# A change to a kernel

A Trainium2 kernel in Tile. Each change is traced through the code before it is run; then its result is given, and at the end why.

## The inputs

From the reference program:

~~~python
D_MODEL = 1024
BATCH = 1
SEQ = 256
DEPTH = 1
CTX_LEN = 256
GRID_W = 64
EPS = 1e-6
ATT_HEADS = 8
ATT_KV_HEADS = 2
ATT_GROUP = ATT_HEADS // ATT_KV_HEADS
HEAD_DIM = 128
ROPE_PAIRS_PER_AXIS = HEAD_DIM // 4
ROPE_THETA = 10000.0
Q_BLOCK = 128
GLA_HEADS = 4
GLA_DK = 64
GLA_DV = 128
GLA_RANK = 16
GLA_TAU = 16.0
GLA_CHUNK = 64
HY_WIDTH = 512
HY_ORDER = 2
HY_BANDS = 16
HY_EMB = 1 + 2 * HY_BANDS
HY_FFN = 64
HY_DECAY_SLOW = -math.log(1e-2) / 1.5
HY_DECAY_FAST = -math.log(1e-2) / 0.3
N_EXPERTS = 16
N_GROUPS = 4
EXPERTS_PER_GROUP = N_EXPERTS // N_GROUPS
TOP_K = 2
D_EXPERT = 512
N_BRANCH = 3
ATT_Q_W = ATT_HEADS * HEAD_DIM
ATT_KV_W = ATT_KV_HEADS * HEAD_DIM
GLA_K_W = GLA_HEADS * GLA_DK
GLA_V_W = GLA_HEADS * GLA_DV
KV_SPLITS = (ATT_KV_W, ATT_KV_W, GLA_K_W, GLA_V_W, 2 * GLA_RANK)
REST_SPLITS = (ATT_Q_W, GLA_K_W, GLA_V_W, 3 * HY_WIDTH, N_BRANCH * D_MODEL)
N_KV_COLS = sum(KV_SPLITS)
N_IN = N_KV_COLS + sum(REST_SPLITS)
DEPTH_2 = 2
PLE_DIM = 256
def setup_inputs(seed=0):
    out = dict(first_inputs(seed))
    for name, value in second_inputs(seed + 1).items():
        if name != "x":
            out[name + "_2"] = value
    return out
def setup_inputs(seed=0):
    import zlib
    import numpy as np
    out = dict(_drawn_inputs(seed))
    spreads = {}
    factors = {'q_norm_g': 8.0,
     'k_norm_g': 8.0,
     'gla_ba': 8.0,
     'gla_norm_g': 5.134,
     'hy_conv_b': 4.454,
     'hy_pos_b1': 8.0,
     'hy_sin_freq': 8.0,
     'hy_pos_b2': 5.719,
     'hy_decay': 2.85,
     'ab_q_norm_2': 8.0,
     'ab_kv_norm_2': 8.0,
     'c_subln_2': 8.0,
     'ffn_conv_b_2': 8.0}
    for name, (base, spread) in spreads.items():
        noise = np.random.default_rng([zlib.crc32(name.encode()), seed]).standard_normal(out[name].shape)
        drawn = base * np.exp(spread * noise) if base else spread * noise
        out[name] = jnp.asarray(drawn.astype(out[name].dtype))
    for name, factor in factors.items():
        out[name] = (out[name] * factor).astype(out[name].dtype)
    return out
~~~

## The kernel

This version passes the check below. Parts that the changes do not touch are left out, as marked.

~~~python
import math
from contextlib import ExitStack
import numpy as np
import concourse.bass as bass
import concourse.tile as tile
from concourse import mybir
F32 = mybir.dt.float32
F32R = mybir.dt.float32r
I32 = mybir.dt.int32
AF = mybir.ActivationFunctionType
OP = mybir.AluOpType
AX = mybir.AxisListType.X
PSUM = bass.MemoryType.PSUM
N = 256
D = 1024
CAP = 64
N_EXP = 16
ALPHA = 4 ** 0.25
# ... lines 19 to 31 stand in the diff
    s = np.arange(128)[:, None]
    t = np.arange(128)[None, :]
    same = (s // 64) == (t // 64)
    sixteenth = f32(1 / 16)
    one = {}
    one["ident"] = np.eye(128)
    one["incl_f"] = (s <= t) & same
    one["incl_b"] = (s >= t) & same
    one["suf_f"] = (s > t) & same
    one["suf_b"] = (s < t) & same
    one["low"] = s > t
    one["up"] = s < t
    one["ones"] = np.ones((128, 128))
    one["pick"] = np.tile(s % 32 == 0, (1, 128))
    one["ind"] = (np.arange(128)[:, None] // 64) == np.arange(2)[None, :]
# ... lines 47 to 53 stand in the diff
    inv = (f32(10000.0) ** (-np.arange(32, dtype=f32) / f32(32))).astype(f32)
    ang = np.concatenate([(tok // 64).astype(f32)[:, None] * inv, (tok % 64).astype(f32)[:, None] * inv], 1)
    cos, sin = np.cos(ang), np.sin(ang)
    c2 = np.concatenate([cos, cos], 1).reshape(2, 128, 128)
    s2 = np.concatenate([-sin, sin], 1).reshape(2, 128, 128)
    one["cos2"] = c2.transpose(1, 0, 2).reshape(128, 256)
    one["sin2"] = s2.transpose(1, 0, 2).reshape(128, 256)
# ... lines 61 to 65 left out
    one["fwd"] = fwd.transpose(1, 0, 2).reshape(128, 1024)
# ... lines 67 to 71 left out
    one["inv"] = inv_t.transpose(1, 0, 2).reshape(128, 1024)
    tf = np.arange(256, dtype=f32)
# ... lines 74 to 78 left out
    one["zt"] = zt
    for nm, rot in (("invf_a", 16), ("invf_b", 32)):
        e = np.arange(0, rot, 2, dtype=f32) / f32(rot)
        one[nm] = np.tile((f32(1) / (f32(500000.0) ** e).astype(f32)).astype(f32)[None, :], (128, 1))
# ... lines 83 to 87 left out
    one["lnc"] = lnc.transpose(1, 0, 2).reshape(128, 512)
    cols, groups, at, n = {}, {}, [], 0
    for g, names in CGROUPS.items():
        start = n
        for k in names.split():
            v = np.asarray(one[k], dtype=f32)
            cols[k] = (g, slice(n - start, n - start + v.shape[1]))
            at.append(v)
# ... lines 96 to 106 left out
def lay_out(I):
# ... lines 108 to 112 left out
    eo = np.concatenate([np.arange(0, 128, 2), np.arange(1, 128, 2)])
# ... lines 114 to 127 left out
    wg, wu, wd = (I["moe_w_" + k][0] for k in ("gate", "up", "down"))
    out["moe_gu"] = np.concatenate([pack(np.concatenate([wg[e], wu[e]], 1), 2, 1024) for e in range(N_EXP)], 0)
    out["moe_down"] = np.concatenate([pack(wd[e], 2, 1024) for e in range(N_EXP)], 0)
# ... lines 131 to 159 left out
    out["par"] = np.ascontiguousarray(np.concatenate([par[k] for k, _ in PAR], 1))
# ... lines 161 to 166 left out
    og = np.concatenate([np.arange(1, 128, 2), np.arange(0, 128, 2)])
# ... lines 168 to 191 left out
def stream_order():
    o = []
    def add(name, lo, hi, kt, cols, cut="k"):
        for i in range(lo, hi):
            o.append((name, i, kt, cols, cut))
# ... lines 197 to 203 left out
    for b in range(3):
# ... lines 205 to 210 left out
                add("w_gog", 0, 2, 4, 512)
        if b == 0:
            add("w_hyu", 0, 6, 8, 256, "c")
            add("w_br_att", 0, 4, 8, 256, "c")
        else:
            for j in range(2):
                add("w_br_gla" if b == 1 else "w_br_hy", j, j + 1, 4, 512, "c")
# ... lines 218 to 228 stand in the diff
    add("ab_kv", 0, 1, 2, 1024)
    add("ab_out", 0, 4, 2, 1024, "c")
    for i in range(2):
        if i:
            for n in range(4):
                add("c_qk", 2 * n, 2 * n + 2, 4, 512)
                add("c_v", n, n + 1, 8, 256)
            add("c_out", 0, 4, 2, 1024, "c")
        add(f"ple_proj{i}", 0, 1, 2, 1024)
        for j in range(11):
            add(f"ffn_gate{i}", j, j + 1, 8, 256, "c")
            add(f"ffn_up{i}", j, j + 1, 8, 256, "c")
            if j in range(1, 9):
                add(f"ffn_down{i}", j - 1, j, 2, 1024)
# ... lines 243 to 249 stand in the diff
AHEAD = {None: 3}
NEAR = 4
class Clocked:
    now = {"P": 0.0, "S": 0.0, "V": 0.0}
    there, last, table = {}, 0.0, None
    def __init__(self, engine, kind):
        self.engine, self.kind = engine, kind
    def __getattr__(self, name):
# ... lines 258 to 260 left out
        def call(*args, **kw):
# ... lines 262 to 267 left out
            else:
# ... lines 269 to 271 left out
                if k == "S" and args[2] not in (Clocked.table, AF.Copy, AF.Identity, AF.Square, AF.Abs):
# ... lines 273 to 285 left out
class Side:
    def __init__(self):
        self.jobs = []
    def add(self, gen):
        self.jobs.append([gen, max(Clocked.now["S"], Clocked.now["V"]) + 0.15])
        return gen
    def step(self):
# ... lines 293 to 295 left out
        if wait is self:
            self.jobs.pop(0)
# ... lines 298 to 301 left out
    def tick(self):
        if self.jobs and Clocked.now["P"] >= self.jobs[0][1]:
            self.step()
    def finish(self, g):
        while any(j[0] is g for j in self.jobs):
            self.step()
def program(ctx, tc, A, out, dump=None):
# ... lines 309 to 311 left out
    sb = ctx.enter_context(tc.tile_pool(name="sb", bufs=1))
    pp = ctx.enter_context(tc.tile_pool(name="pp", bufs=8, space=PSUM))
    V, S, G, P = nc.vector, nc.scalar, nc.gpsimd, nc.tensor
    V, S, P = Clocked(V, "V"), Clocked(S, "S"), Clocked(P, "P")
    Clocked.now.update(P=0.0, S=0.0, V=0.0)
    Clocked.there.clear()
    uid = [0]
    def T(shape, name, dt=F32, tag=None):
        n = 4
        for s in shape[1:]:
            n *= s
        if tag is None:
            for t, lim in (("us", 128), ("uh", 512), ("u1", 1024), ("u2", 2048), ("u4", 4096), ("u8", 8192)):
                if n <= lim:
                    tag = t
                    break
        uid[0] += 1
        t = sb.tile(list(shape), dt, tag=tag, bufs=BUFS.get(tag, 1), name=f"{name}{uid[0]}")
        return t
    def T2(shape, name):
        n = 4 * math.prod(shape[1:])
        if n > 4096:
            return T(shape, name + "H", F32R), T(shape, name + "L", F32R)
        t = T([shape[0], 2, *shape[1:]], name, F32R)
        return t[:, 0], t[:, 1]
    def PS(name="ps"):
        uid[0] += 1
        t = pp.tile([128, 512], F32, tag="ps", bufs=8, name=f"{name}{uid[0]}")
        return t
    def mm3(ps, aH, aL, bH, bL, start, stop):
        P.matmul(ps, aH, bH, start=start, stop=False)
        P.matmul(ps, aH, bL, start=False, stop=False)
        P.matmul(ps, aL, bH, start=False, stop=stop)
    def split(h, l, src):
        S.activation(h, src, AF.Copy)
        V.tensor_tensor(l, src, h, op=OP.subtract)
    def bcast(ap, cols):
        return bass.AP(tensor=ap.tensor, offset=ap.offset, ap=[[0, 128], [1, cols]])
    def rsqrt(v, n, tag="us"):
# ... lines 351 to 353 left out
        for _ in range(3):
# ... lines 355 to 358 left out
    def rsqrt1(v, eps):
        w, y, a = (T([128, 1], "rs") for _ in range(3))
        V.tensor_scalar(w, v, eps, -0.5, op0=OP.add, op1=OP.mult)
        V.tensor_scalar(y.bitcast(I32), w.bitcast(I32), -0.5, 519526879.0, op0=OP.mult, op1=OP.add)
        for _ in range(3):
# ... lines 364 to 367 left out
    pieces = [(i, u) for i, o in enumerate(order) for u in range(PIECES.get(o[4], 1))]
    raws, halves = {}, {}
    pos = {"raw": 0, "split": 0, "take": 0}
    def load(depth=None):
        at = order[pieces[min(pos["take"], len(pieces) - 1)][0]][0]
        while pos["raw"] < len(order):
            i = pos["raw"]
            name, b, kt, cols, _ = order[i]
            if len(raws) >= (depth or (RAW_MOE if at[:3] == name[:3] == "moe" else RAW.get(at, RAW[None]))):
                break
            t = T([128, kt, cols], "raw", tag="u8")
# ... lines 379 to 381 left out
    def stream(depth=0):
        load()
        here = pieces[min(pos["take"], len(pieces) - 1)][0]
        depth = depth or AHEAD.get(order[here][0], AHEAD[None])
        while pos["split"] < len(pieces) and len(halves) <= depth:
            i, u = pieces[pos["split"]]
# ... lines 388 to 390 left out
            if cut is not None:
# ... lines 392 to 399 left out
                halves[i, u] = T2(list(w.shape), "w")
                split(*halves[i, u], w)
                if u == n - 1:
                    raws.pop(i)
                    load()
            pos["split"] += 1
    def take(name, b, u=0):
        i, v = pieces[pos["take"]]
        assert order[i][:2] == (name, b) and u == v, (order[i], v, name, b, u)
        stream()
        pos["take"] += 1
        return halves.pop((i, u)) if order[i][4] is not None else raws.pop(i)
    side = Side()
    def lin_tok(name, first, nk, xs, mts, cols, evac, sub=None, cut=2, hold=0, ready=None):
        ps = {m: PS() for m in mts}
        at, n, kept = 0, nk * cut, []
        def go(m, w, at, last):
# ... lines 417 to 423 left out
            side.tick()
        for i in range(n):
            w = take(name, first + i // cut, i % cut)
# ... lines 427 to 430 left out
            if i < hold:
                kept.append((w, at))
# ... lines 433 to 440 left out
    def lin_two(name, xs, evac, ready):
        ps = {(n, m): PS() for n in range(2) for m in range(2)}
        for part in ((0, 1, 2, 3, 4, 5), (6, 7)):
            kept = []
            for m in range(2):
                for j, i in enumerate(part):
                    n, u = divmod(i, 4)
                    if m == 0:
                        kept.append(take(name, 2 * n + u // 2, u % 2))
# ... lines 450 to 463 left out
    def feat_block(name, b, x, per=1):
        for u in range(2):
            wh, wl = take(name, b, u)
            for j in range(per):
# ... lines 468 to 471 left out
                side.tick()
                if g % 2:
                    yield ps
    cg = {}
    def load_consts(g, eng):
        sp = CSPAN[g]
        t = T([128, sp.stop - sp.start], "c_" + g, tag="c_base" if g == "base" else None)
        eng.dma_start(t, A["cdata"][:, sp])
        cg[g] = t
    def C(name):
        g, sl = CCOLS[name]
        return cg[g][:, sl]
    par = T([128, NPAR], "par", tag="par")
    S.dma_start(par, A["par"])
    load_consts("base", S)
    load_consts("zt", S)
    xc = []
    for name in ("x", "ctx"):
        t = T([128, 2, D], name)
        nc.sync.dma_start(t, A[name].rearrange("(m p) d -> p m d", p=128))
        xc.append(t)
    load_consts("fwd", S)
# ... lines 494 to 502 left out
    ident = C("ident")
# ... lines 504 to 513 left out
        V.tensor_scalar(k, k, magic, None, op0=OP.subtract)
# ... lines 515 to 519 left out
    def hy_filters():
# ... lines 521 to 533 left out
        hid = None
        for i, w in enumerate((w1, w2)):
# ... lines 536 to 542 left out
            hid = T([64, 256], "hid")
# ... lines 544 to 574 left out
        ps = PS()
# ... lines 576 to 604 left out
        for w, src, base in ((0, E_, 0), (1, O_, 256)):
# ... lines 606 to 625 left out
    for i, src in enumerate(xc):
# ... lines 627 to 632 left out
    for i, src in enumerate(xc):
# ... lines 634 to 637 left out
    for src in xc:
# ... lines 639 to 694 left out
    def attention():
# ... lines 696 to 719 left out
        for m in range(2):
            src = aq[:, m].rearrange("p (h d) -> p h d", h=8)
# ... lines 722 to 740 left out
        for m in range(4):
            src = kv[:, m, :256].rearrange("p (h d) -> p h d", h=2)
# ... lines 743 to 779 left out
        def turn(h):
            pt = pts[h] = T([128, 4, 2, 128], "pT")
            for m in range(2):
                ps = PS()
                e, _ = probs.pop((h, m))
# ... lines 785 to 827 left out
    ps = PS()
# ... lines 829 to 832 left out
    def gla():
        load_consts("gla", S)
        gain = T([128, 128], "gain", tag="uh")
        S.dma_start(gain, bcast(A["gla_g"], 128))
        wa = T([33, 512], "wa", tag="u2")
# ... lines 838 to 843 left out
        yield 6.0
        las = T([128, 2, 2, 512], "la")
        for i in (2, 3, 0, 1):
# ... lines 847 to 853 left out
            if i == 3:
                yield
        la, cla = las[:, 0], las[:, 1]
        yield
        kw = T([128, 2, 512], "kw")
        for i in range(2):
            ps = PS()
            P.matmul(ps[:, :256], C("low"), cla[:, i, :256], start=True, stop=i == 1)
            if i == 0:
                P.matmul(ps[:, :256], C("ones16"), cla[:, 1, :256], start=False, stop=True)
            P.matmul(ps[:, 256:], C("up"), cla[:, i, 256:], start=True, stop=i == 0)
            if i == 1:
                P.matmul(ps[:, 256:], C("ones16"), cla[:, 0, 256:], start=False, stop=True)
# ... lines 867 to 869 left out
        ps = PS()
        for i in range(2):
            for dp in range(4):
                c = (i * 4 + dp) * 2
                P.matmul(ps[:, c:c + 2], la[:, i, dp * 128:dp * 128 + 128], C("ind"), start=True, stop=True)
        dec = T([128, 2, 4, 2], "gdec")
        S.activation(dec.rearrange("p i d c -> p (i d c)"), ps[:, :16], AF.Exp)
        yield
        states = {}
        for d in range(2):
# ... lines 880 to 886 left out
            S.activation(Sf.rearrange("p a c -> p (a c)"), ps, AF.Copy)
        attb = T([128, 2, 4, 128], "att")
        V.memset(attb, 0.0)
        yield
# ... lines 891 to 895 left out
        def direction(d):
            w = "fb"[d]
            for i in ((0, 1), (1, 0))[d]:
                cols = slice(d * 256, d * 256 + 256)
                ps = PS()
                P.matmul(ps[:, :256], C("incl_" + w), la[:, i, cols], start=True, stop=True)
                P.matmul(ps[:, 256:], C("suf_" + w), la[:, i, cols], start=True, stop=True)
# ... lines 903 to 911 left out
                yield
                ps = PS()
                for z in range(2):
                    for p in range(2):
                        P.transpose(ps[:, (2 * z + p) * 128:(2 * z + p) * 128 + 128], qk[:, z, p * 128:p * 128 + 128], ident)
                qkT = T([128, 2, 2, 128], "qkT")
                S.activation(qkT.rearrange("p z a t -> p (z a t)"), ps, AF.Copy)
# ... lines 919 to 928 left out
                yield
# ... lines 930 to 937 left out
                for n, r in enumerate(order):
# ... lines 939 to 945 left out
                    yield
# ... lines 947 to 956 left out
        while both:
            both = [g for g in both if next(g, g) is not g]
            yield
        while "gog" not in st:
            yield
# ... lines 962 to 965 left out
        yH, yL = T2([128, 4, 256], "yg")
        st["ygla"] = (yH, yL)
        ys = []
        for h in range(2):
# ... lines 970 to 980 left out
            ys.append(y)
        yield
        for h2 in range(2):
            ps = PS()
            for a in range(2):
                for i in range(2):
                    P.transpose(ps[:, a * 256 + i * 128:a * 256 + i * 128 + 128], ys[a][:, 2 * i + h2], ident)
            split(yH[:, 2 * h2:2 * h2 + 2], yL[:, 2 * h2:2 * h2 + 2], ps.rearrange("p (a t) -> p a t", a=2))
        dump("yglaH", yH)
        dump("yglaL", yL)
    glj = gla()
    def gate_cols():
        gog = T([128, 2, 512], "gog")
        lin_tok("w_gog", 0, 2, xs_of(hs[0]), range(2), 512, lambda m, ps: S.activation(gog[:, m], ps, AF.Copy))
        st["gog"] = gog
    def hyena_cols():
# ... lines 997 to 999 left out
        for b in range(6):
# ... lines 1001 to 1008 left out
            side.tick()
        st["uc"] = uc
    def hyena():
        while "uc" not in st:
            yield
        load_consts("fwd", S)
        load_consts("inv", S)
        yield 6.0
        fH, fL = T2([128, 2, 512], "fwd")
        split(fH, fL, C("fwd").rearrange("p (m f) -> p m f", m=2))
        invH, invL = T2([128, 4, 256], "inv")
        split(invH, invL, C("inv").rearrange("p (k t) -> p k t", k=4))
        zH, zL = T2([128, 2, 512], "z")
        x1 = T([128, 2, 512], "x1t")
        for m in range(2):
            ps = PS()
            for c in range(4):
                P.transpose(ps[:, c * 128:c * 128 + 128], st["uc"][2][:, c, m * 128:m * 128 + 128], ident)
            split(zH[:, m], zL[:, m], ps)
            ps = PS()
            for c in range(4):
                P.transpose(ps[:, c * 128:c * 128 + 128], st["uc"][0][:, c, m * 128:m * 128 + 128], ident)
            S.activation(x1[:, m], ps, AF.Copy)
        yield
        for o in range(2):
            YH, YL = T2([128, 4, 512], "Y")
            sp = st["spec"][o]
            sC, sD = sp[:, 0], sp[:, 1]
            for ft in range(2):
# ... lines 1038 to 1052 left out
                split(YH[:, ft], YL[:, ft], a)
                split(YH[:, 2 + ft], YL[:, 2 + ft], c)
                yield
            if o == 0:
                zH, zL = T2([128, 2, 512], "z")
                for m in range(2):
# ... lines 1059 to 1064 left out
                    split(zH[:, m], zL[:, m], z)
                yield
            else:
                yH, yL = T2([128, 4, 256], "yh")
                st["yhy"] = (yH, yL)
                for c2 in range(2):
# ... lines 1071 to 1074 left out
                            mm3(ps[:, a * 256:a * 256 + 256], YH[:, k, c], YL[:, k, c], invH[:, k], invL[:, k], k == 0, k == 3)
                    y = T([128, 2, 256], "yt")
                    V.tensor_tensor(y, ps.rearrange("p (a t) -> p a t", a=2), st["uc"][1][:, 2 * c2:2 * c2 + 2], op=OP.mult)
                    split(yH[:, 2 * c2:2 * c2 + 2], yL[:, 2 * c2:2 * c2 + 2], y)
        dump("yhyH", yH)
        dump("yhyL", yL)
    side.finish(hyf)
# ... lines 1082 to 1087 stand in the diff
        hf, k = divmod(i, 8)
        w = take("mod2", i)
        if k == 0:
            acc2[hf] = PS("mod")
        mod_rows(w, k, acc2[hf])
        if k == 4:
            st["bm"] = bm = T([128, 512], "bm")
# ... lines 1095 to 1097 left out
        if k == 7:
            bm = st["bm"]
            V.tensor_tensor(bm, acc2.pop(hf), bm, op=OP.add)
    def mod_spread():
        if "bm" in st and not acc2:
            r = st.pop("bm")
            ps = [PS() for _ in range(4)]
            for j in range(4):
                P.matmul(ps[j], C("pick")[32 * j:32 * j + 32], r[32 * j:32 * j + 32], start=True, stop=True)
            for q in range(2):
                t = T([128, D], "mod2")
                for n in range(2):
                    S.activation(t[:, n * 512:n * 512 + 512], ps[2 * q + n], AF.Copy)
                mod2.append(t)
    msum = mH = mL = None
    n_mod = 0
    for b, br in ((2, "att"), (1, "gla"), (0, "hy")):
        g = T([128, 8, 256], "gate")
        for j in range(4):
            ps, = feat_block("w_brg", 4 * b + j, by_k(hs[0]))
            S.activation(g[:, 2 * j:2 * j + 2], ps.rearrange("p (a t) -> p a t", a=2), AF.Copy)
# ... lines 1119 to 1121 left out
            side.tick()
# ... lines 1123 to 1127 left out
        side.finish({"att": att, "gla": glj, "hy": hyj}[br])
        y = st["y" + br]
        ys = y.__getitem__ if br == "att" else by_k(y)
        if br == "hy":
            mH, mL = T2([128, 8, 256], "m")
        per = 2 if br == "att" else 4
        for i in range(8 // per):
            for j, ps in enumerate(feat_block("w_br_" + br, i, ys, per // 2)):
# ... lines 1136 to 1140 left out
                if br == "hy":
                    split(mH[:, c], mL[:, c], msum[:, c])
            side.tick()
            if br != "att":
                for _ in range(2):
# ... lines 1146 to 1150 left out
    def lin_sq(name, xs, evac, before=()):
        ps = {(m, n): PS() for m in range(2) for n in range(2)}
        kept = []
        def go(m, n, q, w):
# ... lines 1155 to 1157 left out
            side.tick()
        for q in range(4):
            if q in before:
                before[q]()
            if q == 2 and "prepare" in st:
                st.pop("prepare")()
            for n in range(2):
                w = (n, q, take(name, q, n))
                go(0, *w)
                if q > 0:
                    kept.append(w)
# ... lines 1169 to 1183 left out
        V.scalar_tensor_tensor(mod2[2], mod2[2], 1.0, g2n, op0=OP.add, op1=OP.mult)
# ... lines 1185 to 1187 left out
    h2H, h2L = T2([128, 2, D], "h2")
    h2T = T([128, 8, 256], "h2T")
    h2s = {}
    def ev_out(m, ps):
        gate1, shift2, scale2, _ = mod2
# ... lines 1193 to 1203 left out
        V.tensor_tensor(h, h, shift2, op=OP.add)
        h2s[m] = h
    lin_sq("w_out", xs_of((mH, mL)), ev_out, {1: spread})
    gate2 = mod2[3]
# ... lines 1208 to 1211 left out
    for m in range(2):
        c = slice(m * 128, m * 128 + 128)
        for k4 in range(2):
            ps = PS()
            for k in range(4):
                P.transpose(ps[:, k * 128:k * 128 + 128], h2s[m][:, (4 * k4 + k) * 128:(4 * k4 + k) * 128 + 128], ident)
            S.activation(h2T[:, 4 * k4:4 * k4 + 4, c], ps.rearrange("p (k t) -> p k t", k=4), AF.Copy)
        for k in range(8):
            P.matmul(psr[:, m * 16:m * 16 + 16], h2T[:, k, c], rw[:, k], start=m + k == 0, stop=m == 1 and k == 7)
    E3 = [128, 2, N_EXP]
    def R(shape, name):
        return T(shape, name, tag="us")
    sc = R(E3, "scores")
    S.activation(sc.rearrange("p m e -> p (m e)"), psr[:, :32], AF.Tanh, scale=0.5)
    for m in range(2):
        S.activation(h2H[:, m], h2s[m], AF.Copy)
    V.tensor_scalar(sc, sc, 0.5, 0.5, op0=OP.mult, op1=OP.add)
# ... lines 1229 to 1236 left out
    V.tensor_reduce(gs, pr, axis=AX, op=OP.max)
    def first_max(v, n, prio):
        shape = [128, 2, n]
        mx = R([128, 2], "fm")
        V.tensor_reduce(mx, v, axis=AX, op=OP.max)
        p = R(shape, "fp")
        V.tensor_tensor(p, v, mx.unsqueeze(2).to_broadcast(shape), op=OP.is_equal)
        V.tensor_tensor(p, p, prio.unsqueeze(1).to_broadcast(shape), op=OP.mult)
        V.tensor_reduce(mx, p, axis=AX, op=OP.max)
        V.tensor_tensor(p, p, mx.unsqueeze(2).to_broadcast(shape), op=OP.is_equal)
        return p
    big = 3.0e38
    grp = first_max(gs.rearrange("p (m g) -> p m g", g=4), 4, C("prio")[:, 12:16])
    ing = R(E3, "ing")
    V.tensor_copy(ing.rearrange("p m (g e) -> p (m g) e", e=4), grp.rearrange("p m g -> p (m g)").unsqueeze(2).to_broadcast([128, 8, 4]))
    V.tensor_tensor(sel, sel, ing, op=OP.mult)
    V.tensor_scalar(ing, ing, big, -big, op0=OP.mult, op1=OP.add)
    V.tensor_tensor(sel, sel, ing, op=OP.add)
    oh1 = first_max(sel, N_EXP, C("prio"))
    V.scalar_tensor_tensor(sel, oh1, -big, sel, op0=OP.mult, op1=OP.add)
    oh2 = first_max(sel, N_EXP, C("prio"))
    mask, gates = R(E3, "mask"), R(E3, "gates")
    V.tensor_tensor(mask, oh1, oh2, op=OP.add)
    V.tensor_tensor(gates, mask, sc, op=OP.mult)
    den = R([128, 2], "den")
    V.tensor_reduce(den, gates, axis=AX, op=OP.add)
    V.reciprocal(den, den)
    V.tensor_tensor(gates, gates, den.unsqueeze(2).to_broadcast(E3), op=OP.mult)
    dump("gates", gates)
    ps = PS()
    P.matmul(ps[:, 0:16], C("up"), mask[:, 0], start=True, stop=True)
    P.matmul(ps[:, 16:32], C("up"), mask[:, 1], start=True, stop=False)
    P.matmul(ps[:, 16:32], C("ones16"), mask[:, 0], start=False, stop=True)
    P.matmul(ps[:, 32:48], C("ones"), mask[:, 0], start=True, stop=False)
    P.matmul(ps[:, 32:48], C("ones"), mask[:, 1], start=False, stop=True)
    rank = R(E3, "rank")
    V.tensor_copy(rank.rearrange("p m e -> p (m e)"), ps[:, :32])
    most = R([128, 1], "most")
    V.tensor_reduce(most, ps[:, 32:48], axis=AX, op=OP.max)
    most_i = T([128, 1], "mosti", I32, tag="us")
# ... lines 1277 to 1280 left out
    with tc.If(full > CAP):
        fw = [T([128, 1024], "full") for _ in range(3)]
        gu = {(q, m): PS("full") for q in range(2) for m in range(2)}
        fps = [PS("full") for _ in range(2)]
        hfs, hts = ([T([128, 512], "full") for _ in range(2)] for _ in range(2))
        turn = [0]
        for e in range(N_EXP):
# ... lines 1288 to 1297 left out
            for m in range(2):
# ... lines 1299 to 1301 left out
                V.tensor_scalar(hf, hf, gates[:, m, e:e + 1], None, op0=OP.mult)
                for k in range(4):
                    P.transpose(ps[:, k * 128:k * 128 + 128], hf[:, k * 128:k * 128 + 128], ident)
                S.activation(ht, ps, AF.Copy)
            for k in range(4):
                w = fetch("down", 4 * e + k)
# ... lines 1308 to 1310 left out
            for m in range(2):
                for n in range(2):
                    o = x1[:, m, n * 512:n * 512 + 512]
                    V.tensor_tensor(hfs[m], gu[n, m], gate2[:, n * 512:n * 512 + 512], op=OP.mult)
                    V.tensor_tensor(o, o, hfs[m], op=OP.add)
    keep = R([128, 1], "keep")
    V.tensor_scalar(keep, most, float(CAP), None, op0=OP.is_le)
    V.tensor_scalar(gates, gates, keep, None, op0=OP.mult)
    pa = [[PS("pa") for _ in range(2)] for _ in range(2)]
# ... lines 1320 to 1335 stand in the diff
            ps = PS()
            for k in range(4):
# ... lines 1338 to 1361 stand in the diff
    for w, n in (("a", 8), ("b", 16)):
        ang = T([128, 2, n], "ang", tag="us")
        for m in range(2):
            V.tensor_scalar(ang[:, m], C("invf_" + w), posf[:, m:m + 1], None, op0=OP.mult)
        af = ang.rearrange("p m n -> p (m n)")
        k = T([128, 2 * n], "rk", tag="us")
        magic = 12582912.0
        V.tensor_scalar(k, af, 1 / (2 * math.pi), magic, op0=OP.mult, op1=OP.add)
        V.tensor_scalar(k, k, magic, None, op0=OP.subtract)
# ... lines 1371 to 1373 left out
        c2, s2 = T([128, 2, 2, n], "c2", tag="uh"), T([128, 2, 2, n], "s2", tag="uh")
# ... lines 1375 to 1382 left out
    pr = T([128, 2, 64], "lamp", tag="u1")
    lp = lp.rearrange("p (a b d) -> p a b d", a=2, b=2)
    V.tensor_tensor(pr, lp[:, :, 0], lp[:, :, 1], op=OP.mult)
    l2 = T([128, 2], "lam2")
    V.tensor_reduce(l2, pr, axis=AX, op=OP.add)
    S.activation(l2, l2, AF.Exp)
    V.scalar_tensor_tensor(lam, l2[:, 1:2], -LAMBDA_INIT, l2[:, 0:1], op0=OP.add, op1=OP.subtract)
    V.tensor_scalar(sg, Pc("subln"), 1.0 - LAMBDA_INIT, None, op0=OP.mult)
    gated, hids, done = {}, {}, {}
    low, high = slice(0, 64), slice(64, 128)
# ... lines 1393 to 1399 stand in the diff
            t = T([128, 512], "gu")
            S.activation(t, ps, AF.Copy)
            gated[e] = t
    def hidden(e):
        t = gated.pop(e)
        ps = PS()
# ... lines 1406 to 1457 stand in the diff
            c = slice(n * 512, n * 512 + 512)
            if n:
                V.tensor_copy(x[:, m, c], pa[m][n])
            else:
                S.activation(x[:, m, c], pa[m][n], AF.Copy)
    def feat_tile(hl, src, m, nk):
        c = slice(m * 128, m * 128 + 128)
        for k4 in range(0, nk, 4):
            w = min(4, nk - k4)
            ps = PS()
            for a in range(w):
                P.transpose(ps[:, a * 128:a * 128 + 128], src[:, m, (k4 + a) * 128:(k4 + a) * 128 + 128], ident)
            v = ps[:, :w * 128].rearrange("p (a t) -> p a t", a=w)
            split(hl[0][:, k4:k4 + w, c], hl[1][:, k4:k4 + w, c], v)
    def to_feat(src, nk):
        hl = T2([128, nk, 256], "x")
        for m in range(2):
            feat_tile(hl, src, m, nk)
        return hl
    def rope2(v, w, m, nh):
        c2, s2 = rot[w]
        n = c2.shape[3]
        t = T([128, nh, 2, n], "rp", tag="u1")
# ... lines 1481 to 1484 left out
        V.tensor_tensor(v4, v4, t, op=OP.add)
    def soft(ps, scale, e, nb, sm, add=None):
# ... lines 1487 to 1490 left out
        V.tensor_reduce(nb, p2, axis=AX, op=OP.max)
# ... lines 1492 to 1494 left out
    def diagonal(r):
        n = r.shape[1]
        d = T([128, n, 128], "diag", tag="u1")
        V.reciprocal(r, r)
        for m in range(n):
            V.tensor_scalar(d[:, m], ident, r[:, m:m + 1], None, op0=OP.mult)
# ... lines 1501 to 1509 left out
    def turn_head(e, d=None):
        t = T([128, 2, 256], "pp", tag="u4")
        ps = PS()
        for m in range(2):
            for k in range(2):
                o, i = ps[:, (k * 2 + m) * 128:(k * 2 + m) * 128 + 128], e[:, m, k * 128:k * 128 + 128]
                if d is None:
                    P.transpose(o, i, ident)
                else:
                    P.matmul(o, i, d[:, m], start=True, stop=True)
        S.activation(t, ps.rearrange("p (k t) -> p k t", k=2), AF.Copy)
        return t
    def pair_attention(get, scale, add, v, y, base):
        probs, pts = {}, {}
        yH, yL = y
        def weigh(p):
# ... lines 1526 to 1530 left out
            split(yH[:, base + p], yL[:, base + p], ps[:, :256])
        for p in range(6):
            if 0 < p < 5:
                for a in range(2):
                    pts[2 * p - 2 + a] = turn_head(*probs.pop(2 * p - 2 + a))
# ... lines 1536 to 1539 left out
            if p < 4:
                new = []
                for ps in banks:
                    e, s = T([128, 2, 256], "pe"), T([128, 2, 2], "sm")
                    soft(ps, scale, e, s[:, 0], s[:, 1], add)
                    new.append((e, s[:, 1]))
                yield
                for a, (e, sm) in enumerate(new):
                    probs[2 * p + a] = e, diagonal(sm)
            yield
    def load_p(i):
        pt = T([128, 2, 256], "pt")
        S.dma_start(pt, A[f"p{i}"].rearrange("(k p) t -> p k t", p=128))
        hl = T2([128, 2, 256], "p")
        split(*hl, pt)
        return hl
    def ple_proj(i, p):
        o = T([128, 2, D], "pq")
        ws = [take(f"ple_proj{i}", 0, k) for k in range(2)]
        for m in range(2):
            for n in range(2):
                ps = PS("pq")
                for k in range(2):
                    h, l = xs_of(p)(k, m)
                    c = slice(n * 512, n * 512 + 512)
                    mm3(ps, h, l, ws[k][0][:, 0, c], ws[k][1][:, 0, c], k == 0, k == 1)
                S.activation(o[:, m, n * 512:n * 512 + 512], ps, AF.Copy)
        return o
    def mixer_ab(x, evac):
        load_consts("win", S)
        p = load_p(0)
        lnc = C("lnc").rearrange("p (m t) -> p m t", m=2)
        xf = T2([128, 8, 256], "x")
# ... lines 1573 to 1577 left out
        for n in range(2):
            lin_tok("ab_c", 2 * n, 2, xs, range(2), 336, lambda m, ps: S.activation(lat[:, m, n * 336:n * 336 + 336], ps[:, :336], AF.Copy),
# ... lines 1580 to 1593 left out
        def ev_qk(n, m, ps):
            S.activation(qk[n][:, m], ps, AF.Copy)
            rope2(qk[n][:, m].rearrange("p (h d) -> p h d", h=8)[:, :, :16], "a", m, 8)
        va = T([128, 2, 512], "va")
        for n in range(3):
            lin_tok("ab_a", 2 * n, 2, xs, range(2), 512, (lambda m, ps: ev_qk(n, m, ps)) if n < 2 else lambda m, ps: S.activation(va[:, m], ps, AF.Copy))
# ... lines 1600 to 1605 left out
        y = T2([128, 8, 256], "ab")
# ... lines 1607 to 1609 left out
        ja = side.add(pair_attention(get_a, 0.125, lnc, va, y, 0))
        side.tick()
        qb = T([128, 2, 768], "qb")
        for n in range(2):
            lin_tok("ab_q", n, 1, xs_of(cq), range(2), 384, lambda m, ps: S.activation(qb[:, m, n * 384:n * 384 + 384], ps[:, :384], AF.Copy), cut=3)
        kb = T([128, 2, 8, 96], "kb")
        vb = T([128, 2, 8, 64], "vb")
        ps = {(m, n): PS() for m in range(2) for n in range(2)}
        for u in range(2):
            wh, wl = take("ab_kv", 0, u)
# ... lines 1620 to 1623 left out
        for m in range(2):
            for n in range(2):
                p3 = ps[m, n].rearrange("p (h d) -> p h d", h=4)
                S.activation(kb[:, m, 4 * n:4 * n + 4, :64], p3[:, :, :64], AF.Copy)
                S.activation(vb[:, m, 4 * n:4 * n + 4], p3[:, :, 64:], AF.Copy)
            V.tensor_copy(kb[:, m, :, 64:], lat[:, m, 640:].unsqueeze(1).to_broadcast([128, 8, 32]))
            rope2(qb[:, m].rearrange("p (h d) -> p h d", h=8)[:, :, 64:], "b", m, 8)
        side.tick()
        bT = []
        for t in (qb.rearrange("p m (h d) -> p m h d", h=8), kb):
            h_, l_ = T2([96, 8, 256], "bT")
            for h in range(0, 8, 2):
                ps = PS()
                for a in range(2):
                    for m in range(2):
                        P.transpose(ps[:96, a * 256 + m * 128:a * 256 + m * 128 + 128], t[:, m, h + a], ident)
                split(h_[:, h:h + 2], l_[:, h:h + 2], ps[:96].rearrange("p (a t) -> p a t", a=2))
                if h % 4:
                    side.tick()
            bT += [h_, l_]
        jb = side.add(pair_attention(lambda h: [t[:, h] for t in bT], 96 ** -0.5, None, vb.rearrange("p m h d -> p m (h d)"), y, 4))
        side.tick()
        side.finish(ja)
        st["p"] = p
        lin_sq("ab_out", xs_of(y), evac, {2: lambda: side.finish(jb)})
        dump("abH", y[0])
    def mixer_c(x, evac):
        xf = T2([128, 8, 256], "x")
        xs = xs_of(xf)
        yH, yL = T2([128, 8, 256], "yc")
        def attention(n, qk, vc):
# ... lines 1655 to 1659 left out
            es = [T([128, 2, 2, 256], "pe") for _ in range(2)]
            for j, ps in enumerate(banks):
                a, h = j % 2, j // 2
                soft(ps, 0.125, es[h][:, a], nb[:, a, h], sm[:, a, h])
            yield
            V.reciprocal(sm[:, 1], sm[:, 1])
            V.scalar_tensor_tensor(sm[:, 1], sm[:, 1], lam, sm[:, 0], op0=OP.mult, op1=OP.mult)
            for h, e in enumerate(es):
# ... lines 1668 to 1671 left out
            yield
            pts = [turn_head(e[:, 0]) for e in es]
            yield
            ps = PS("oc")
            for h, pt in enumerate(pts):
# ... lines 1677 to 1681 left out
            S.activation(o.rearrange("p h d -> p (h d)"), ps, AF.Copy)
# ... lines 1683 to 1689 left out
            yield
            ps = PS()
            for h in range(2):
                for m in range(2):
                    P.transpose(ps[:, h * 256 + m * 128:h * 256 + m * 128 + 128], o[:, 2 * m + h], ident)
            k, p2 = slice(2 * n, 2 * n + 2), ps.rearrange("p (a t) -> p a t", a=2)
            S.activation(yH[:, k], p2, AF.Copy, scale=sg)
            V.scalar_tensor_tensor(yL[:, k], p2, sg, yH[:, k], op0=OP.mult, op1=OP.subtract)
# ... lines 1698 to 1700 left out
        for n in range(4):
            qk, vc = T([128, 2, 512], "qk"), T([128, 2, 256], "vc")
            lin_tok("c_qk", 2 * n, 2, xs, range(2), 512, lambda m, ps: S.activation(qk[:, m], ps, AF.Copy),
# ... lines 1704 to 1743 left out
    def ffn(i, xf, evac):
# ... lines 1745 to 1747 left out
        hid, ws = {}, {}
        def down(j, m, k):
            hH, hL = hid[j]
            if (j, k) not in ws:
                ws[j, k] = take(f"ffn_down{i}", j, k)
            wh, wl = ws[j, k]
            c = slice(m * 128, m * 128 + 128)
            for n in range(2):
                v = slice(n * 512, n * 512 + 512)
                mm3(pd[m][n], hH[:, k, c], hL[:, k, c], wh[:, 0, v], wl[:, 0, v], j == 0 and k == 0, j == 10 and k == 1)
            if m:
                ws.pop((j, k))
# ... lines 1760 to 1817 left out
~~~

## The check

Each version is built for the chip and then run in the instruction-level simulator with its race detector on. The run must end, and the outputs must be finite and agree with the reference within bounds. A version can fail by a data race, a semaphore race, a deadlock, NaN or inf, wrong values, a read of memory that it has not written, or a refusal by the build. The simulator fills memory that was never written with NaN and refuses most reads of bytes that still belong to an earlier tile. Tile gives a tile its slot at its first write; tiles of one tag take their slots in the order in which the code first writes them, while other ready work may be reordered; a deadlock over slots is found when the kernel is built.

## Change 1, to the kernel above

~~~diff
--- before.py
+++ after.py
@@ -19,13 +19,14 @@
 LAMBDA_INIT = 0.8 - 0.6 * math.exp(-0.3)
 FF = 2816
 CGROUPS = {
-    "base": "ident ones pick up ones16 slots prio invf_a invf_b",
+    "base": "ident ones up ones16 slots prio invf_a invf_b",
     "gla": "incl_f incl_b suf_f suf_b low ind",
     "rope": "cos2 sin2",
     "fwd": "fwd",
     "zt": "zt ntn",
     "inv": "inv",
     "win": "lnc",
+    "pick": "pick",
 }
 def shape_constants():
     f32 = np.float32
@@ -47,7 +48,7 @@
     for k in ("incl_f", "incl_b", "suf_f", "suf_b", "low", "up", "ind"):
         one[k] = one[k] * sixteenth
     one["ones16"] = np.ones((128, 128)) / 16
-    one["slots"] = np.tile(np.arange(64)[None, :] / 16, (128, 2))
+    one["slots"] = np.tile(np.arange(64)[None, :] / 16, (128, 1))
     one["prio"] = np.tile((16 - np.arange(16))[None, :], (128, 1))
     tok = np.arange(256)
     one["ntn"] = np.stack([-(tok[:128] / f32(256)), -(tok[128:] / f32(256))], 1)
@@ -218,11 +219,12 @@
                 add("mod2", m2, m2 + 2, 1, 2048, None)
                 m2 += 2
     add("w_out", 0, 4, 2, 1024, "c")
-    for e in range(N_EXP + 1):
-        if e < N_EXP:
-            add("moe_gu", 4 * e, 4 * e + 4, 2, 1024, None)
-        if e:
-            add("moe_down", 2 * e - 2, 2 * e, 2, 1024, None)
+    for e in range(N_EXP):
+        add("moe_gu", 4 * e, 4 * e + 4, 2, 1024, None)
+        if e > 1 and e % 2 == 0 or e == N_EXP - 1:
+            g = (e - 1) // 2
+            for i in (0, 2, 1, 3):
+                add("moe_down", 4 * g + i, 4 * g + i + 1, 2, 1024, None)
     add("ab_c", 0, 4, 4, 336)
     add("ab_a", 0, 6, 4, 512)
     add("ab_q", 0, 2, 3, 384, "3")
@@ -243,7 +245,7 @@
         add(f"ffn_down{i}", 8, 11, 2, 1024)
         add(f"ple_gate{i}", 0, 4, 4, 512)
     return o
-BUFS = {"u8": 19, "u4": 8, "u2": 6, "u1": 3, "uh": 4, "us": 7}
+BUFS = {"u8": 19, "u4": 8, "u2": 6, "u1": 4, "uh": 4, "us": 7}
 RAW = {None: 3, "mod1": 8, "moe_gu": 9, "moe_down": 9}
 RAW_MOE = 15
 PIECES = {"k": 2, "c": 2, "3": 3, "": 1}
@@ -1082,6 +1084,7 @@
     hyj = hyena()
     glj = side.add(glj)
     hyj = side.add(hyj)
+    load_consts("pick", S)
     acc2, mod2 = {}, []
     def mod_block(i):
         mod_spread()
@@ -1320,16 +1323,13 @@
     for m in range(2):
         for n in range(2):
             P.matmul(pa[m][n], ident, x1[:, m, n * 512:n * 512 + 512], start=True, stop=False)
-    g2 = T([128, 512], "g2")
-    for n in range(2):
-        S.activation(g2[n * 64:n * 64 + 64], gate2[n * 64:n * 64 + 64, n * 512:n * 512 + 512], AF.Copy)
     grouped = {}
-    def gather(e):
-        dp = T([128, 2, 2, 2, 64], "dp", F32R)
+    def gather(g):
+        dp = T([128, 2, 2, 64], "dp", F32R)
         for m in range(2):
             for a in range(2):
-                V.tensor_scalar(dp[:, m, a].rearrange("p d s -> p (d s)"), C("slots"), rank[:, m, e + a:e + a + 1],
-                                mask[:, m, e + a:e + a + 1], op0=OP.is_equal, op1=OP.mult)
+                e = 2 * g + a
+                V.tensor_scalar(dp[:, m, a], C("slots"), rank[:, m, e:e + 1], mask[:, m, e:e + 1], op0=OP.is_equal, op1=OP.mult)
         yield
         xg = T([128, 8, 2, 64], "xg")
         for kq in range(2):
@@ -1338,24 +1338,21 @@
                 c = slice((kq * 4 + k) * 128, (kq * 4 + k) * 128 + 128)
                 for m in range(2):
                     for w, src in enumerate((h2H, h2L)):
-                        P.matmul(ps[:, k * 128:k * 128 + 128], src[:, m, c], dp[:, m, :, 0], start=m + w == 0, stop=m + w == 2)
+                        P.matmul(ps[:, k * 128:k * 128 + 128], src[:, m, c], dp[:, m], start=m + w == 0, stop=m + w == 2)
             V.tensor_copy(xg[:, kq * 4:kq * 4 + 4], ps.rearrange("p (k a s) -> p k a s", k=4, a=2))
             yield
         ps = PS()
+        for m in range(2):
+            d = dp[:, m].rearrange("p a s -> p (a s)").bitcast(F32)
+            P.transpose(ps[:, m * 128:m * 128 + 128], d, ident)
         for a in range(2):
             for m in range(2):
-                P.transpose(ps[:, a * 256 + m * 128:a * 256 + m * 128 + 128], dp[:, m, a].rearrange("p d s -> p (d s)").bitcast(F32), ident)
-        back = T([128, 2, 256], "back", F32R)
-        S.activation(back, ps.rearrange("p (a t) -> p a t", a=2), AF.Copy)
-        yield
-        ps = PS()
-        for a in range(2):
-            for m in range(2):
-                P.matmul(ps[:, a:a + 1], dp[:, m, a].rearrange("p d s -> p (d s)").bitcast(F32), gates[:, m, e + a:e + a + 1], start=m == 0, stop=m == 1)
-        gsl = T([128, 2], "gsl")
-        V.tensor_copy(gsl, ps[:, :2])
-        for a in range(2):
-            grouped[e + a] = (xg[:, :, a], back[:, a], gsl[:, a:a + 1])
+                d = dp[:, m].rearrange("p a s -> p (a s)").bitcast(F32)
+                P.matmul(ps[a * 64:a * 64 + 64, 256:257], d[:, a * 64:a * 64 + 64], gates[:, m, 2 * g + a:2 * g + a + 1], start=m == 0, stop=m == 1)
+        back, gsl = T([128, 256], "back", F32R), T([128, 1], "gsl")
+        S.activation(back, ps[:, :256], AF.Copy)
+        V.tensor_copy(gsl, ps[:, 256:257])
+        grouped[g] = (xg, back, gsl)
     posf = T([128, 2], "posf")
     V.tensor_copy(posf, posi)
     rot = {}
@@ -1393,7 +1390,7 @@
     def gate_up(e, i, ps):
         w = take("moe_gu", 4 * e + i)
         for k in range(2):
-            x = grouped[e][0][:, 2 * i + k]
+            x = grouped[e // 2][0][:, 2 * i + k, e % 2]
             for a, q in enumerate((low, high)):
                 P.matmul(ps[q], x, w[:, k, a * 512:a * 512 + 512], start=i + k == 0, stop=i + k == 4)
         if i == 3:
@@ -1406,52 +1403,55 @@
         for f in range(4):
             P.transpose(ps[:, f * 128:f * 128 + 128], t[:, f * 128:f * 128 + 128], ident)
         p4 = ps.rearrange("p (f w s) -> p f w s", f=4, w=2)
-        hid = T([128, 4, 64], "hid")
+        if e % 2 == 0:
+            hids[e // 2] = T([128, 2, 4, 64], "hid")
+        hid = hids[e // 2][:, e % 2]
         S.activation(hid, p4[:, :, 0], AF.Silu)
         V.tensor_tensor(hid, hid, p4[:, :, 1], op=OP.mult)
-        hids[e] = hid
-    def down(e):
-        hid = hids.pop(e)
-        _, back, gsl = grouped.pop(e)
+    def down(g):
+        _, back, gsl = grouped.pop(g)
+        hid = hids.pop(g)
+        ps = [PS(), PS()]
+        for i in range(2):
+            ws = [take("moe_down", 4 * g + 2 * a + i) for a in range(2)]
+            for k in range(2):
+                for n in range(2):
+                    for a, q in enumerate((low, high)):
+                        P.matmul(ps[n][q], hid[:, a, 2 * i + k], ws[a][:, k, n * 512:n * 512 + 512], start=i + k == 0, stop=i + k == 2)
+        done[g] = back, []
+        for n in range(2):
+            hl = T2([128, 512], "y")
+            y = T([128, 512], "y")
+            V.scalar_tensor_tensor(y, ps[n], gsl, gate2[:, n * 512:n * 512 + 512], op0=OP.mult, op1=OP.mult)
+            split(*hl, y)
+            done[g][1].append(hl)
+    def combine(g):
+        back, ys = done.pop(g)
+        for n in range(2):
+            for m in range(2):
+                for w in range(2):
+                    P.matmul(pa[m][n], back[:, m * 128:m * 128 + 128], ys[n][w], start=False, stop=g == N_EXP // 2 - 1 and w == 1)
+    side.finish(side.add(gather(0)))
+    for e in range(N_EXP):
+        g = e // 2
+        if e % 2 == 0 and e + 2 < N_EXP:
+            nxt = side.add(gather(g + 1))
         ps = PS()
-        for i in range(2):
-            w = take("moe_down", 2 * e + i)
-            for k in range(2):
-                for a, q in enumerate((low, high)):
-                    P.matmul(ps[q], hid[:, 2 * i + k], w[:, k, a * 512:a * 512 + 512], start=i + k == 0, stop=i + k == 2)
-        yH, yL = T2([128, 512], "y")
-        y = T([128, 512], "y")
-        V.scalar_tensor_tensor(y, ps, gsl, g2, op0=OP.mult, op1=OP.mult)
-        split(yH, yL, y)
-        done[e] = (yH, yL, back)
-    def combine(e):
-        yH, yL, back = done.pop(e)
-        for m in range(2):
-            for w, y in enumerate((yH, yL)):
-                for n, q in enumerate((low, high)):
-                    P.matmul(pa[m][n], back[q, m * 128:m * 128 + 128], y[q], start=False, stop=e == N_EXP - 1 and w == 1)
-    side.finish(side.add(gather(0)))
-    for e in range(N_EXP + 1):
-        if e < N_EXP:
-            if e % 2 == 0 and e + 2 < N_EXP:
-                nxt = side.add(gather(e + 2))
-            ps = PS()
-            for i in range(4):
-                gate_up(e, i, ps)
-                if i == 0 and e > 1:
-                    combine(e - 2)
-                if i == 1 and e:
-                    hidden(e - 1)
-                if i > 1:
-                    side.tick()
-            if e % 2 and e + 1 < N_EXP:
-                side.finish(nxt)
-        else:
-            combine(e - 2)
-            hidden(e - 1)
-        if e:
-            down(e - 1)
-    combine(N_EXP - 1)
+        for i in range(4):
+            gate_up(e, i, ps)
+            if i == 1 and e:
+                hidden(e - 1)
+            if i == 2 and e % 2 and g:
+                combine(g - 1)
+            if i != 1:
+                side.tick()
+        if e % 2 and e + 1 < N_EXP:
+            side.finish(nxt)
+        if e % 2 == 0 and g:
+            down(g - 1)
+    hidden(N_EXP - 1)
+    down(N_EXP // 2 - 1)
+    combine(N_EXP // 2 - 1)
     x = T([128, 2, D], "x2")
     def sum_x(m):
         for n in range(2):
~~~

### Trace

1. Hunks in order.
 - `CGROUPS`: `pick` leaves "base" for a new last group.
 - `slots`: 128 columns become 64.
 - `stream_order`: moe_down now comes per pair of experts, in the order 0, 2, 1, 3.
 - `BUFS`: "u1" goes from 3 to 4.
 - `load_consts("pick", S)` is added before `mod_block`.
 - `g2` is removed and `gather` takes a pair index. `dp` shrinks to 1024 bytes, and `back`/`gsl` share one PSUM bank.
 - `gate_up`, `hidden`, `down`, `combine` and the main loop are rewritten per pair.

2. Does `C("pick")` have a writer before its first read? `load_consts` makes [128,128] F32, 512 bytes, tag "uh", fills it by DMA and sets `cg["pick"]`. The printed reader is `mod_spread`, reached through `mod_block` or `spread`, both after the load. An earlier reader, in the mod1 lines, would fail on `cg[g]`. Those lines are left out and no printed line has one. The column map comes from the same `CGROUPS` loop, so the slice is 0:128.

3. Does that tile starve "uh" (4 slots)? It lives until the last `mod_spread`, around `w_out`. Its printed neighbour in that span is `gain`, which makes two. The four `c2`/`s2` tiles fill all four slots, but they are written after the expert setup, when pick's last matmul is already issued. Some gla and attention lines are left out, so a small risk stays.

4. Space. The tags give u8 19×8192=155648, u4 32768, u2 12288, u1 4096, uh 2048 and us 896, in total 207744. `c_base` is now 4×128+64+16+8+16=616 columns, 2464 bytes, for a total of 210208. Before, it was 206720+3232=209952. Growth is 256 bytes. The Trainium skill's SBUF page gives about 208 KiB usable, which leaves about 2,600 for `par` and any tag not shown. `NPAR` is not printed, so the sum cannot be finished. Only an earlier slack under 256 bytes would break it.

5. Stream against takes. The order adds down group (e-1)//2 at e=2 (0), 4 (1), ..., 14 (6) and 15 (7). The loop runs `down(g - 1)` after gate_up of e=2 (0), e=4 (1), ..., e=14 (6), and `down(7)` after e=15. Within a group, i=0 takes 4g, 4g+2 and i=1 takes 4g+1, 4g+3, which is the stream's 0, 2, 1, 3. The assertion in `take` holds at every trip. Block 4g+2a+i is 2e+i for e=2g+a, the right half of that expert's weights.

6. Are hidden tiles ready? `hidden(2g)` runs in trip 2g+1 and allocates `hids[g]`. `hidden(2g+1)` runs at i==1 of trip 2g+2, and `down(g)` ends that trip. For the last pair, `hidden(15)` precedes `down(7)`. Trip 1 hits `if e % 2 == 0` with e-1=0 and allocates. `combine(0)` comes at e=3 after `down(0)` at e=2, `combine(6)` at e=15, and `combine(7)` last with stop. Every key exists when popped.

7. `gather`: `dp[:, m, a]` is [128,64], `C("slots")` is [128,64] and the scalars are [128,1]. Rank and slots are both in sixteenths, so equality is kept. The gather matmul's moving operand `dp[:, m]` is [128,2,64] with an output of 128 columns. Each k group is finished before the next start clears the bank's bits, so no partial sum is lost.

8. Mixed bank: do the gate matmuls at column 256 damage the transposes at 0:256? The PSUM page of the Trainium skill says a start clears bits over the bank and the written quadrants, not data. The transposes need no later accumulation. Group a=0 writes partitions 0:64 and a=1 writes 64:128. These are different quadrants, so the start for a=1 does not clear a=0's bits, and each group's m=1 adds correctly. The stationary [128,64] output at partition 64 is column tile 64, which is legal. ScalarE then VectorE read the same bank. Tile orders same-bank accesses of two engines.

9. Values. The transposed `dp` has partition a*64+s and column m*128+t. `gsl` has the gate of expert 2g+a at that same partition. `xg[:, 2*i+k, e % 2]` is [128,64] for the right expert. In `down`, `ps[n][q]` gets hid chunk 2i+k against `ws[a][:, k, n half]`. Each bank's two halves start once in disjoint quadrants, so they do not clear one another. `gate2[:, n half]` covers all 128 partitions and replaces `g2`. The instruction has one PSUM input, so it is legal. `combine` contracts over all 128 (a,s) rows, summing both experts into `pa[m][n]`. Empty slots carry zero rows in `xg` and zero `gsl`.

10. u1 with four slots. The ticks in trip 2g are at i=0, 2, 3, at most three steps: dp, first xg half, second half. The fourth step, which writes `back(g+1)`, comes in trip 2g+1 at the earliest. Live then are back(g-1), until `combine(g - 1)` at i==2, back(g), dp(g+1) and back(g+1): four of four. At trip 2g+2 dp(g+1) and back(g-1) are gone, so dp(g+2) fits. `pr` is read and dead before `gather(0)` starts.

11. Other tags. In us, `gsl(g+1)` is first written after `down(g - 1)` has read `gsl(g-1)`, so two are live, beside rank, mask, gates and the `lam` tile. u4 holds gate2, `row_b`, two xg and two y pairs: six of eight. u2 holds one or two `gu`, one `hid` and a short-lived `y`. In u8, 15 raws, h2H, h2L and the two weights in use of a pair make 19 of 19. A load that waits there waits for matmuls already issued before it in code order, whose operands are loaded, so no cycle forms.

12. PSUM: `pa` holds four banks. `down` takes two, the next `gate_up` one and a gather or hidden one: four more, eight in all. Each of these four is drained, in code order, before a ninth bank is first written.

13. Weighing: no certain fault appears. The riskiest new access is the gate sum inside the transpose bank, closed by `ps[a * 64:a * 64 + 64, 256:257]` on separate quadrants. What remains is unseen: an early reader of `pick`, the size of `par`, and held "uh" tiles. The forecast is a pass.

Verdict before the run: it passes the check (chance of passing: 81 in 100).

### Result

The version passed the check.

## Why change 1 passed

A near version deadlocked:

~~~text
DeadlockException: Deadlock detected!
Tile dp718_5820 (needed by I-5821, InstTensorScalarPtr from kernel.py::285) is waiting for a slot of tag 'u1' of pool 'sb' (bufs=3); all of that tag's slots are held by back694_5696, back708_5781, hid712_5796.
Tile raw732_5904 (needed by I-5905, InstDMACopy from kernel.py::380) is waiting for a slot of tag 'u8' of pool 'sb' (bufs=19); all of that tag's slots are held by h2H594_3909, h2L595_3910, raw632_4107, raw633_4109, raw634_4111, raw635_4113, raw698_5710, raw699_5716, raw702_5741, raw706_5768, raw710_5785, raw713_5799, raw714_5805, raw717_5814, raw719_5825, raw722_5839, raw725_5864, raw730_5892, raw731_5894.
[cut]
~~~

From that version to this one:

~~~diff
--- before.py
+++ after.py
@@ -20,5 +20,5 @@
 FF = 2816
 CGROUPS = {
-    "base": "ident ones pick up ones16 slots prio invf_a invf_b",
+    "base": "ident ones up ones16 slots prio invf_a invf_b",
     "gla": "incl_f incl_b suf_f suf_b low ind",
     "rope": "cos2 sin2",
@@ -27,4 +27,5 @@
     "inv": "inv",
     "win": "lnc",
+    "pick": "pick",
 }
 def shape_constants():
@@ -245,5 +246,5 @@
         add(f"ple_gate{i}", 0, 4, 4, 512)
     return o
-BUFS = {"u8": 19, "u4": 8, "u2": 6, "u1": 3, "uh": 4, "us": 7}
+BUFS = {"u8": 19, "u4": 8, "u2": 6, "u1": 4, "uh": 4, "us": 7}
 RAW = {None: 3, "mod1": 8, "moe_gu": 9, "moe_down": 9}
 RAW_MOE = 15
@@ -1084,4 +1085,5 @@
     glj = side.add(glj)
     hyj = side.add(hyj)
+    load_consts("pick", S)
     acc2, mod2 = {}, []
     def mod_block(i):
@@ -1402,10 +1404,12 @@
             P.transpose(ps[:, f * 128:f * 128 + 128], t[:, f * 128:f * 128 + 128], ident)
         p4 = ps.rearrange("p (f w s) -> p f w s", f=4, w=2)
-        hid = T([128, 4, 64], "hid")
+        if e % 2 == 0:
+            hids[e // 2] = T([128, 2, 4, 64], "hid")
+        hid = hids[e // 2][:, e % 2]
         S.activation(hid, p4[:, :, 0], AF.Silu)
         V.tensor_tensor(hid, hid, p4[:, :, 1], op=OP.mult)
-        hids[e] = hid
     def down(g):
         _, back, gsl = grouped.pop(g)
+        hid = hids.pop(g)
         ps = [PS(), PS()]
         for i in range(2):
@@ -1414,5 +1418,5 @@
                 for n in range(2):
                     for a, q in enumerate((low, high)):
-                        P.matmul(ps[n][q], hids[2 * g + a][:, 2 * i + k], ws[a][:, k, n * 512:n * 512 + 512], start=i + k == 0, stop=i + k == 2)
+                        P.matmul(ps[n][q], hid[:, a, 2 * i + k], ws[a][:, k, n * 512:n * 512 + 512], start=i + k == 0, stop=i + k == 2)
         done[g] = back, []
         for n in range(2):
~~~

The easiest place to break is tag "u1" in the pair pipeline. In the near version `hid = T([128, 4, 64], "hid")` is 1024 bytes, so it shared "u1" with `dp` and `back`. Its message shows a `dp` waiting while two `back` tiles and one `hid` hold all three slots.

Traced in code (likely, since the message gives no pair numbers): at trip 2g, `dp(g+1)` finds `back(g-1)`, `back(g)` and `hid(2g-2)`. That `hid` is freed by `down(g-1)`, which also needs `hid(2g-1)`. That tile is first written at i==1, after `dp(g+1)`, and tiles of one tag are first written in code order. `back(g-1)` waits for `combine(g-1)`, which is later still. The "u8" wait for a raw tile is likely the stalled stream behind it.

Here `hids[e // 2] = T([128, 2, 4, 64], "hid")` is 2048 bytes, tag "u2". So "u1" holds at most two `back` tiles plus one `dp`, or three `back` tiles once that `dp` has been read. `"u1": 4` leaves one spare. Three slots with the new `hid` would likely suffice (not run). Four with the old one would likely fail, needing both backs, `dp` and two `hid` tiles (not run). The rule comes from the stated slot order and the code; the message confirms the holders.

On a chip. No chip run of this version is shown, and a pass in the simulator leaves that open.

The trace in hindsight. The forecast was right. Steps 6, 10 and 11 decided it together: one pair-wide `hid` in "u2", down before its successor is allocated, and "u1" within its slots.

Step 10 is false in "Live then are back(g-1) ... dp(g+1) and back(g+1): four of four". The transposes and gate matmuls that last read `dp(g+1)` precede the copy that first writes `back(g+1)`, so three tiles must be live, not four. The error was on the safe side.

The byte totals in step 4 recount correctly: 210208, growth 256, about 2,600 left. Steps 2, 3 and 4 rested on left-out lines: an early `pick` reader, other "uh" tiles and the size of `par`. The pass settles these for the check.

To carry over. When a software pipeline is regrouped, sort each tile by byte size into its tag and count what is live at each first write, including a tile of the same tag that the releasing step needs but that is written after the waiting one.
